# A change to a kernel

A Trainium2 kernel in raw Bass. Each change is traced through the code before it is run; then its result is given, and at the end why.

## The inputs

From the reference program:

~~~python
D_MODEL = 1024
BATCH = 1
SEQ = 1024
DEPTH = 1
DEC_BATCH = 8
DEC_SEQ = 8
PAST_LEN = 1024
PAGE_SIZE = 128
N_HEADS = 8
QK_NOPE = 64
QK_ROPE = 32
V_HEAD = 64
Q_RANK = 384
KV_RANK = 256
MLA_WIDTH = N_HEADS * V_HEAD
QK_SCALE = (QK_NOPE + QK_ROPE) ** -0.5
ROPE_BASE = 10000.0
Q_BLOCK = 128
N_GROUPS = 8
GROUP_DIM = 64
GMLP_WIDTH = N_GROUPS * GROUP_DIM
CHUNK = 128
OFF_KV = Q_RANK
OFF_KR = OFF_KV + KV_RANK
OFF_G = OFF_KR + QK_ROPE
IN_COLS = OFF_G + 2 * GMLP_WIDTH
MIX_WIDTH = MLA_WIDTH + GMLP_WIDTH
D_FF = -(-8 * D_MODEL // (3 * 256)) * 256
EPS = 1e-6
kernel_name = "hymba_mla_gmlp_decoder_step"
_drawn_inputs = setup_inputs
def setup_inputs(seed: int = 0) -> dict:
    key = jax.random.key(seed)
    ks = iter(jax.random.split(key, 32))
    f32 = jnp.float32
    def nrm(shape, scale):
        return jax.random.normal(next(ks), shape, f32) * scale
    def gain(shape):
        return 1.0 + 0.05 * jax.random.normal(next(ks), shape, f32)
    n_pages = PAST_LEN // PAGE_SIZE
    n_used = DEC_BATCH * n_pages
    n_pool = n_used + (n_used + 3) // 4
    page_table = jax.random.permutation(next(ks), n_pool)[:n_used].reshape(DEC_BATCH, n_pages).astype(jnp.int32)
    return {
        "x_prompt": nrm((BATCH, SEQ, D_MODEL), 1.0),
        "x_sample": nrm((DEC_BATCH, DEC_SEQ, D_MODEL), 1.0),
        "cache_ckv": nrm((DEPTH, n_pool, PAGE_SIZE, KV_RANK), 1.0),
        "cache_krope": nrm((DEPTH, n_pool, PAGE_SIZE, QK_ROPE), 1.0),
        "page_table": page_table,
        "norm1_g": gain((DEPTH, D_MODEL)),
        "w_in": nrm((DEPTH, D_MODEL, IN_COLS), D_MODEL ** -0.5),
        "q_norm_g": gain((DEPTH, Q_RANK)),
        "w_q_up": nrm((DEPTH, Q_RANK, N_HEADS * (QK_NOPE + QK_ROPE)), Q_RANK ** -0.5),
        "kv_norm_g": gain((DEPTH, KV_RANK)),
        "w_uk": nrm((DEPTH, KV_RANK, N_HEADS, QK_NOPE), KV_RANK ** -0.5),
        "w_uv": nrm((DEPTH, KV_RANK, N_HEADS, V_HEAD), KV_RANK ** -0.5),
        "v_norm_g": gain((DEPTH, GMLP_WIDTH)),
        "v_norm_b": nrm((DEPTH, GMLP_WIDTH), 0.02),
        "w_spatial": nrm((DEPTH, N_GROUPS, CHUNK, CHUNK), CHUNK ** -0.5),
        "b_spatial": 1.0 + nrm((DEPTH, N_GROUPS, CHUNK), 0.1),
        "out_norm_mla_g": gain((DEPTH, MLA_WIDTH)),
        "out_norm_gmlp_g": gain((DEPTH, GMLP_WIDTH)),
        "w_out": nrm((DEPTH, MIX_WIDTH, D_MODEL), MIX_WIDTH ** -0.5),
        "norm2_g": gain((DEPTH, D_MODEL)),
        "w_gate": nrm((DEPTH, D_MODEL, D_FF), D_MODEL ** -0.5),
        "w_up": nrm((DEPTH, D_MODEL, D_FF), D_MODEL ** -0.5),
        "w_down": nrm((DEPTH, D_FF, D_MODEL), D_FF ** -0.5),
        "final_norm_g": gain((D_MODEL,)),
    }
def setup_inputs(seed=0):
    import zlib
    import numpy as np
    out = dict(_drawn_inputs(seed))
    spreads = {}
    factors = {'v_norm_b': 2.873}
    for name, (base, spread) in spreads.items():
        noise = np.random.default_rng([zlib.crc32(name.encode()), seed]).standard_normal(out[name].shape)
        drawn = base * np.exp(spread * noise) if base else spread * noise
        out[name] = __import__('jax').numpy.asarray(drawn.astype(out[name].dtype))
    for name, factor in factors.items():
        out[name] = (out[name] * factor).astype(out[name].dtype)
    return out
~~~

## The kernel

This version passes the check below. Parts that the changes do not touch are left out, as marked.

~~~python
from contextlib import ExitStack
import concourse.bass as bass
from concourse import mybir
F32 = mybir.dt.float32
F32R = mybir.dt.float32r
I32 = mybir.dt.int32
ALU = mybir.AluOpType
ACT = mybir.ActivationFunctionType
AX = mybir.AxisListType
P = 128
D = 1024
SEQ = 1024
NB, TS = 8, 8
NS = NB * TS
T = SEQ + NS
KD = D // P
H = 8
NOPE, ROPE, VH = 64, 32, 64
QK = NOPE + ROPE
QR, KVR = 384, 256
KQ, KC = QR // P, KVR // P
G, GD = 8, 64
GW = G * GD
KG = GW // P
FF = 2816
NF = FF // P
PAGES, PAGE, POOL = 8, 128, 80
EPS = 1e-6
SCALE = QK ** -0.5
CH = [(0, 384), (384, 384), (768, 320)]
NC = len(CH)
# ... lines 32 to 36 left out
J_N5 = J_N4 + NC
NT = 9
# ... lines 39 to 44 left out
N_V, N_SP, N_U, N_IN = 0, 4, 5, 9
N_HEAD = N_IN + KQ + KC + 1
N_OUT = N_HEAD + 2 * PAIRS
# ... lines 48 to 53 stand in the diff
def offsets(n):
    return [*range(0, n - P + 1, P)] + ([n - P] if n % P else [])
def tr_count(u):
# ... lines 57 to 64 left out
def build(nc, d):
    ctx = ExitStack()
    with ctx:
        class Region:
            def __init__(self, start, end=None):
                self.start, self.here, self.end = start, start, end
            def put(self, name, shape, dt=F32):
                n = 4
                for s in shape[1:]:
                    n *= s
                t = nc.alloc_sbuf_tensor_at(name, shape, dt, offset=self.here)
                self.here += (n + 31) // 32 * 32
                assert self.end is None or self.here <= self.end, name
                return t
        small = Region((nc.sbuf_base + 63) // 64 * 64)
        ident = small.put("ident", [P, P])
        ones = small.put("ones", [P, P])
# ... lines 82 to 92 left out
        g2, gf = small.put("g2", [P, KD]), small.put("gf", [P, KD])
        bs, bs8 = small.put("bs", [P, G]), small.put("bs8", [NS, G])
        pages = small.put("pages", [1, NB * PAGES], I32)
        mhalf = small.put("mhalf", [P, 1])
# ... lines 97 to 99 left out
        ve, rv, ssq = (small.put(n, [P, 4]) for n in ("ve", "rv", "ssq"))
        mx, nmx, sm, rsm = (small.put(n, [P, 4]) for n in ("mx", "nmx", "sm", "rsm"))
        A0 = (small.here + 63) // 64 * 64
        B0 = A0 + 8 * T * KD + 1024
# ... lines 104 to 114 left out
        ut = reg.put("ut", [P, 2, GW])
# ... lines 116 to 122 left out
        vH = reg.put("vH", [P, NT, GW], F32R)
# ... lines 124 to 145 left out
        kH, kL = reg.put("kH", [P, 2, SEQ], F32R), reg.put("kL", [P, 2, SEQ], F32R)
        qH, qL = reg.put("qH", [P, 2, SEQ], F32R), reg.put("qL", [P, 2, SEQ], F32R)
# ... lines 148 to 150 left out
        kr = reg.put("kr", [P, T])
        qt_ = reg.put("qt", [P, 3, 384])
        qs = reg.put("qs", [P, NB, H, TS])
        reg = Region(A0, KR0)
        cp1, cp2 = reg.put("cp1", [P, PAGES, REC]), reg.put("cp2", [P, PAGES, REC])
        assert reg.here == A0 + 4 * 8 * SEQ
        cpr = Region(C0 + 4 * KG * T, W0).put("cpr", [P, CB, PAGES, PAGE])
        sp = reg.put("sprob", [NS, 2, NEW + NS])
        reg = Region(B0, PT0)
# ... lines 160 to 162 left out
        reg = Region(PT0, PT1)
# ... lines 164 to 166 left out
        ukT = Region(R0).put("ukT", [NOPE, H, KVR])
        reg = Region(A0, B0)
        mH, mL = reg.put("mH", [P, 2 * KG, T], F32R), reg.put("mL", [P, 2 * KG, T], F32R)
        sq2 = Region(B0).put("sq2", [P, 3, T])
# ... lines 171 to 177 stand in the diff
        acH, acL = reg.put("acH", [P, 2, T], F32R), reg.put("acL", [P, 2, T], F32R)
        st, av = reg.put("st", [P, 2, 384]), reg.put("av", [P, 2, 384])
        htmp = reg.put("htmp", [P, 4, 384])
        ps = ctx.enter_context(nc.psum_tensor("ps", [P, 8, 512], F32))
        psf = ps[:, :, :].rearrange("p b n -> p (b n)")
        def v_tile(t):
            return vf[:, t, :] if t < NT - 1 else vs[0:NS, :]
        def sem(name):
            return ctx.enter_context(nc.semaphore(name))
        ld_norm1, ld_const, ld_cs, ld_uk, ld_uv = (
            sem(n) for n in ("ld_norm1", "ld_const", "ld_cs", "ld_uk", "ld_uv"))
        ld_x = [sem(f"ld_x{c}") for c in range(len(CH1))]
        ld_x2 = [sem(f"ld_x2_{j}") for j in range(4)]
        raw_full = [sem(f"raw_full{s}") for s in range(2)]
        cp_full = [sem(f"cp_full{s}") for s in range(CB)]
        out_v, out_ckv, out_kr, out_y = sem("out_v"), sem("out_ckv"), sem("out_kr"), sem("out_y")
        made, made_r, sp_masked, split_seen, split_hi, split_lo = (
            sem(n) for n in ("made", "made_r", "sp_masked", "split_seen", "split_hi", "split_lo"))
        nm_sq, nm_sum, nm_pick, nm_column, nm_mean, nm_pow, nm_diag, nm_spread = (
            sem("nm_" + n) for n in ("sq", "sum", "pick", "column", "mean", "pow", "diag", "spread"))
        n1_x, n1_hi, n1_lo = (sem("n1_" + n) for n in ("x", "hi", "lo"))
        v_ready, v_gelu, v_b1, v_b2, v_ve, v_rv, v_n1, v_n2, v_fin, v_hi, v_lo = (
            sem("v_" + n) for n in ("ready", "gelu", "b1", "b2", "ve", "rv", "n1", "n2", "fin", "hi", "lo"))
        sp_ready, sp_free = sem("sp_ready"), sem("sp_free")
        u_ready, u_gelu, u_g, u_sq, u_ve, u_rv, u_gn, u_tr, u_out = (
            sem("u_" + n) for n in ("ready", "gelu", "g", "sq", "ve", "rv", "gn", "tr", "out"))
        z_ready, z_free = sem("z_ready"), sem("z_free")
        kr_a, kr_ok, kr_hi, kr_lo = sem("kr_a"), sem("kr_ok"), sem("kr_hi"), sem("kr_lo")
        n2_x, n2_hi, n2_lo = (sem("n2_" + n) for n in ("x", "hi", "lo"))
        gen_ready, gen_free, gen_hi = sem("gen_ready"), sem("gen_free"), sem("gen_hi")
        q_nope, q_cos, q_rope, q_hi, q_lo, q_s = (
            sem("q_" + n) for n in ("nope", "cos", "rope", "hi", "lo", "s"))
        vg_ready, vg_hi, vg_free = sem("vg_ready"), sem("vg_hi"), sem("vg_free")
        s_ready, s_mx, s_nm, s_exp, s_rc, s_pn, s_pd = (
            sem("s_" + n) for n in ("ready", "mx", "nm", "exp", "rc", "pn", "pd"))
        t_ready, t_hi, t_free, pv_x, o_free = (sem(n) for n in ("t_ready", "t_hi", "t_free", "pv_x", "o_free"))
        q4_ready, q4_e = sem("q4_ready"), sem("q4_e")
        s4_ready, s4_mk, s4_mx, s4_nm, s4_exp, s4_rc, s4_n = (
            sem("s4_" + n) for n in ("ready", "mk", "mx", "nm", "exp", "rc", "n"))
        t4_ready, t4_a, t4_b, pv4, o4, a4, a4_e = (
            sem(n) for n in ("t4_ready", "t4_a", "t4_b", "pv4", "o4", "a4", "a4_e"))
        n3_x = sem("n3_x")
        m_hi, m_lo, w_ready, w_free = sem("m_hi"), sem("m_lo"), sem("w_ready"), sem("w_free")
        n4_sq, n4_added = sem("n4_sq"), sem("n4_added")
# ... lines 222 to 228 stand in the diff
        CONST = 16 * len(const_loads)
        def gw(t, j):
# ... lines 231 to 233 left out
        def _(sp_):
            def piece(n, src, width=1024):
                if n >= 2:
                    sp_.wait_ge(split_lo, n - 1)
# ... lines 238 to 257 left out
            sp_.wait_ge(v_fin, NT)
            sp_.dma_start(d["v_out"], vs[0:NS, :]).then_inc(out_v, 16)
            sp_.dma_start(cs[:, :], d["cs"]).then_inc(ld_cs, 16)
            for m in range(KQ + KC + 1):
                piece(N_IN + m, d["w_in"][m])
            for p in range(PAIRS):
                piece(N_HEAD + 2 * p, d["w_qk"][p])
                piece(N_HEAD + 2 * p + 1, d["w_uv"][p], KC * P)
                if p == 0:
                    sp_.wait_ge(n2_x, KQ * NC + KC * NC)
                    sp_.dma_start(d["ckv_out"], ckv[:, :, :]).then_inc(out_ckv, 16)
                    sp_.wait_ge(kr_ok, NC)
                    sp_.dma_start(d["kr_out"], kr[NOPE:QK, :]).then_inc(out_kr, 16)
            for m in range(2):
                piece(N_OUT + m, d["w_out"][m])
            def fetch(b, latents, ropes):
                for j in range(PAGES):
# ... lines 275 to 279 left out
                    if ropes:
                        src = d["cache_r"][bass.ds(page, 1), :, :].rearrange("a p n -> (a p) n")
                        sp_.dma_start(cpr[NOPE:QK, b % CB, j, :], src).then_inc(cp_full[b % CB], 16)
# ... lines 283 to 303 left out
            with sp_.Fori(0, NF // 2) as i:
                for j in range(BODY):
                    n = N_FF + j
                    sp_.wait_ge(split_lo, BODY * i + (n - 1))
                    src = d["w_ff"][bass.ds(BODY * i + j, 1), :, :].rearrange("a p n -> (a p) n")
                    sp_.dma_start(raw[:, n % 2, :], src).then_inc(raw_full[n % 2], 16)
            for c, (c0, n) in enumerate(CH):
                for k in (0, KD // 2):
                    half = slice(k, k + KD // 2)
                    sp_.wait_ge(n5_x, KD * c + k + KD // 2)
                    sp_.dma_start(d["y"][:, half, c0:c0 + n], x2[:, half, c0:c0 + n]).then_inc(out_y, 16)
# ... lines 315 to 319 left out
        def _(pool):
            def split(n, hi, lo, width=1024, turns=0, i=0):
# ... lines 322 to 325 left out
                pool.tensor_scalar(hi, r, 1.0, 0.0, ALU.mult, ALU.add).then_inc(split_hi, 1)
                if lo is not None:
                    pool.wait_ge(split_hi, n + 1 + turns * i)
                    pool.tensor_tensor(lo, r, hi, ALU.subtract).then_inc(split_lo, 1)
            def power(j):
                pool.wait_ge(nm_mean, j + 1)
                pool.tensor_tensor(rt[:, j % 4, :], ms[:, j % 4, :], mhalf[:, :].broadcast_to((P, 3)),
                                   ALU.pow).then_inc(nm_pow, 1)
# ... lines 334 to 339 left out
            pool.memset(ones[:, :], 1.0).then_inc(made, 1)
            pool.memset(mhalf[:, :], -0.5).then_inc(made, 1)
# ... lines 342 to 349 left out
            def spatial_weights():
# ... lines 351 to 355 left out
                pool.affine_select(out=wbd[:, :, :], in_=wbd[:, :, :], compare_op=ALU.is_ge, fill=0.0, base=0,
                                   pattern=[[0, G], [1, NS]], channel_multiplier=-1).then_inc(sp_masked, 1)
# ... lines 358 to 371 stand in the diff
                    spatial_weights()
                elif t in U_SPLITS:
# ... lines 374 to 378 left out
            for t in range(NT):
                m, s = rows(t), t % 4
                pool.wait_ge(u_ve, t + 1)
                pool.tensor_tensor(rv[0:m, s:s + 1], ve[0:m, s:s + 1], mhalf[0:m, :], ALU.pow).then_inc(u_rv, 1)
# ... lines 383 to 385 left out
            pool.wait_ge(u_sq, NT)
            pool.wait_ge(u_g, NT)
            pool.wait_ge(out_v, 16)
            in_piece(1)
            for m in range(2, KQ + KC + 1):
                pool.wait_ge(z_ready, NC * (m - 1))
                in_piece(m)
                if m >= KQ + KC - 1:
                    for j in range(NC):
                        power(J_N2 + NC * (m - KQ - KC + 1) + j)
            def head_pieces(p):
                if p < 2:
                    pool.wait_ge(z_ready, NC * (KQ + KC + 1 if p else KQ + KC))
                else:
                    pool.wait_ge(gen_ready, GEN * (p - 1))
                split(N_HEAD + 2 * p, wH[p % 2][:, :], wL[p % 2][:, :])
# ... lines 402 to 404 left out
                split(N_HEAD + 2 * p + 1, uvH[:, :, :].rearrange(flat), uvL[:, :, :].rearrange(flat), KC * P)
            def query_lo(p):
                for hh in range(2):
                    for c, (c0, n) in enumerate(CH):
                        j = 2 * NC * p + NC * hh + c
                        n = min(n, SEQ - c0)
                        pool.wait_ge(q_hi, j + 1)
                        pool.tensor_tensor(qL[0:QK, hh, c0:c0 + n], qt_[0:QK, j % 3, 0:n],
                                           qH[0:QK, hh, c0:c0 + n], ALU.subtract).then_inc(q_lo, 1)
            def normalise(u):
                for qi in range(3):
                    r, qt = 4 * u + qi, 4 * (u % 2) + qi
                    n = P * (qt + 1)
                    row = prob[:, prob_at(qt):prob_at(qt) + n]
                    pool.wait_ge(s_rc, r + 1)
# ... lines 420 to 425 stand in the diff
            for u in range(UNITS):
                p = u // 4
# ... lines 428 to 463 left out
            def h2_lows():
                for c, (c0, n) in list(enumerate(CH))[1:]:
                    power(J_N4 + c)
                    for k in range(KD):
                        j = KD * c + k
                        pool.wait_ge(h2_hi, j + 1)
                        pool.tensor_tensor(h2L[:, k, c0:c0 + n], htmp[:, j % 4, 0:n], h2H[:, k, c0:c0 + n],
                                           ALU.subtract).then_inc(h2_lo, 1)
# ... lines 472 to 477 left out
        def _(pe):
# ... lines 479 to 482 left out
            def sum_squares(j, bank, sq, k, n):
                pe.wait_ge(nm_sq, j + 1)
                for kk in range(k):
                    last = nc.tensor.matmul(ps[:, bank, 0:n], ones[:, :], sq[:, kk, 0:n], start=kk == 0,
                                            stop=kk == k - 1)
                last.then_inc(nm_sum, 1)
            def spread(j, bank, n):
                pe.wait_ge(nm_diag, j + 1)
                for i, o in enumerate(offsets(n)):
                    last = nc.tensor.matmul(ps[:, bank, o:o + P], ones[:, :], diag[:, i, :],
                                            start=True, stop=True)
                last.then_inc(nm_spread, 1)
# ... lines 495 to 501 left out
            for t in range(NT):
# ... lines 503 to 508 left out
                if t >= 4:
                    pe.wait_ge(v_gelu, t - 3)
                cols = slice(P * t, P * t + m)
                for k in range(KD):
                    if t == 0 and k % 2 == 0:
                        pe.wait_ge(split_lo, N_V + k // 2 + 1)
# ... lines 515 to 524 left out
            def spatial():
                pe.wait_ge(split_lo, N_U)
                pe.wait_ge(v_lo, NT - 1)
                for g in range(G):
# ... lines 529 to 535 left out
                    mm3(out, spH[:, g, :], spL[:, g, :], vH[:, 0:8, cols], vL[:, 0:8, cols],
                        True, True).then_inc(sp_ready, 1)
                pe.wait_ge(v_fin, NT)
                pe.wait_ge(sp_masked, 2)
                pe.wait_ge(sp_free, 5)
                for g in range(G):
# ... lines 542 to 553 stand in the diff
                            pe.wait_ge(split_lo, N_U + k // 2 + 1)
                        last = mm3(ps[0:m, b, :], hH[:, k, cols], hL[:, k, cols], uwH[:, k, :], uwL[:, k, :],
                                   k == 0, k == KD - 1)
# ... lines 557 to 559 left out
                if t >= 2:
                    w = t - 2
                    m, b = rows(w), 5 + w % 2
# ... lines 563 to 571 left out
            pe.wait_ge(u_gelu, NT)
            sums = {9: (0,), 10: (1,), 11: (2,), 15: (3, 4), 16: (5,)}
            spreads = {10: (0,), 11: (1,), 12: (2,), 16: (3, 4), 17: (5,)}
            for m in range(KQ + KC + 1):
                pe.wait_ge(split_lo, N_IN + m + 1)
                s = m % 2
                for c, (c0, n) in enumerate(CH):
# ... lines 579 to 585 left out
                    last.then_inc(z_ready, 1)
                    for j in spreads.get(q, ()):
                        spread(J_N2 + j, 4 + j % NC, CH[j % NC][1])
                    for j in sums.get(q, ()):
                        if j == 0:
                            pe.wait_ge(u_out, NT)
                        elif j >= NC:
                            pe.wait_ge(n2_x, KQ * (j - NC + 1))
                        sum_squares(J_N2 + j, 4 + j % NC, sq1[:, j % 3, :, :], KQ if j < NC else KC,
                                    CH[j % NC][1])
            def query_key(p, i):
                s = p % 2
                if i == 0:
                    pe.wait_ge(split_lo, N_HEAD + 2 * p + 1)
                    if p == 0:
                        pe.wait_ge(n2_lo, 2 * NC)
                        pe.wait_ge(z_free, NC * (KQ + KC))
# ... lines 603 to 633 left out
            def score(u, qi):
                p, hh, blk = u // 4, u // 2 % 2, u % 2
# ... lines 636 to 776 left out
            def sum_x2():
                pe.wait_ge(n4_added, KD - 2)
                pe.wait_ge(nm_sq, J_N4 + NC)
                for c, (c0, n) in enumerate(CH):
                    for i in range(2):
                        last = nc.tensor.matmul(ps[:, 4 + c, 0:n], ones[:, :], sq2[:, 2 * i, c0:c0 + n],
                                                start=i == 0, stop=i == 1)
                last.then_inc(nm_sum, NC)
            for m in range(KD):
                s = m % 2
                pe.wait_ge(split_lo, N_OUT + m + 1)
                for c, (c0, n) in enumerate(CH):
# ... lines 789 to 793 left out
                    elif q == 1:
                        spread(J_N3 + NC - 1, 6, CH[NC - 1][1])
                    for j, k in enumerate(MIXED):
                        if m == 0:
                            pe.wait_ge(m_lo, 2 * KG * c + j + 1)
                        w = slice(P * k, P * k + P)
                        last = mm3(ps[:, q % 4, 0:n], wH[s][:, w], wL[s][:, w], mH[:, k, c0:c0 + n],
# ... lines 801 to 806 stand in the diff
                    for c, (c0, n) in enumerate(CH):
                        q = NC * s + c
                        g0 = 2 * (q % 2)
                        if first and s == 0:
                            spread(J_N4 + c, 4 + c, n)
                        if first and q < 2:
                            pe.wait_ge(w_free, NC * KD)
                        else:
                            pe.wait_ge(f_act, 2 * NC * i + (q - 1))
                        for hi, lo, b in ((wH, wL, g0), (upH, upL, g0 + 1)):
                            if first and s == 0 and b > g0:
                                pe.wait_ge(split_lo, N_FF + 2)
                            for k in range(KD):
# ... lines 820 to 822 left out
                                last = mm3(ps[:, b, 0:n], hi[s][:, w], lo[s][:, w], h2H[:, k, c0:c0 + n],
                                           h2L[:, k, c0:c0 + n], k == 0, k == KD - 1)
                        last.then_inc(gu_ready, 1)
                pe.wait_ge(split_lo, N_FF + BODY + BODY * i)
                for c, (c0, n) in enumerate(CH):
                    pe.wait_ge(f_lo, 2 * NC * i + (NC + c + 1))
                    for m in range(KD):
# ... lines 830 to 832 left out
                        else:
                            pe.wait_ge(y_free, NC * KD * i + (r - 3))
                        w = slice(P * m, P * m + P)
                        for s in range(2):
# ... lines 837 to 855 stand in the diff
                return nc.scalar.activation(out, x, ACT.Copy, scale=scale)
            def squares(j, out, x):
                nc.scalar.activation(out, x, ACT.Square).then_inc(nm_sq, 1)
            def squares1(c):
                c0, n = CH1[c]
                act.wait_ge(ld_x[c], 16)
                if c:
                    act.wait_ge(nm_sum, J_N1 + c)
                squares(J_N1 + c, sq0[:, :, 0:n], x1[:, :, c0:c0 + n])
            def hi1(c):
                c0, n = CH1[c]
                for k in range(KD):
                    act.wait_ge(n1_x, KD * c + k + 1)
                    hi(hH[:, k, c0:c0 + n], x1[:, k, c0:c0 + n]).then_inc(n1_hi, 1)
# ... lines 870 to 876 left out
            for t in range(NT + 1):
                if t == 2:
                    hi1(3)
                    act.wait_ge(ld_const, CONST)
                    hi(cmaskR[:, :], cmask[:, :]).then_inc(made_r, 1)
                    hi(identR[:, :], ident[:, :]).then_inc(made_r, 1)
                if t < NT:
                    m = rows(t)
                    act.wait_ge(v_ready, t + 1)
# ... lines 886 to 894 stand in the diff
                    m = rows(t)
# ... lines 896 to 902 stand in the diff
                    act.wait_ge(u_g, w + 1)
                    nc.scalar.activation(ut[0:m, w % 2, :], mix[0:m, w, :], ACT.Square,
                                         accum_out=ssq[0:m, s:s + 1]).then_inc(u_sq, 1)
                if t >= 2:
                    w = t - 2
                    m = rows(w)
                    act.wait_ge(u_tr, w + 1)
                    hi(gT[:, :, P * w:P * w + m],
                       ps[:, 5 + w % 2, :].rearrange("p (k n) -> p k n", k=KG)[:, :, 0:m]).then_inc(u_out, 1)
            def move(q):
                c0, n = CH[q % NC]
                m = q // NC
                out = cq[:, m, c0:c0 + n] if m < KQ else ckv[:, m - KQ, c0:c0 + n]
                act.wait_ge(z_ready, q + 1)
                hi(out, ps[:, q % 4, 0:n]).then_inc(z_free, 1)
            def squares2(j):
                c0, n = CH[j % NC]
                k, x = (KQ, cq) if j < NC else (KC, ckv)
                act.wait_ge(z_free, NC * (KQ - 1) + j + 1 if j < NC else NC * (KQ + KC - 1) + j - NC + 1)
                if j >= 3:
                    act.wait_ge(nm_sum, J_N2 + j - 2)
                squares(J_N2 + j, sq1[:, j % 3, 0:k, 0:n], x[:, :, c0:c0 + n])
            def hi2(j):
                c0, n = CH[j % NC]
                act.wait_ge(n2_x, KQ * (j + 1) if j < NC else KQ * NC + KC * (j - NC + 1))
                out, x = (cqH, cq) if j < NC else (ckH, ckv)
                hi(out[:, :, c0:c0 + n], x[:, :, c0:c0 + n]).then_inc(n2_hi, 1)
            act.wait_ge(u_ready, NT)
            act.wait_ge(u_tr, NT)
# ... lines 932 to 943 left out
            for hh in range(2):
                hi(kH[NOPE:QK, hh, :], kr[NOPE:QK, 0:SEQ]).then_inc(kr_hi, 1)
# ... lines 946 to 986 left out
            def move_weighed(u):
                p, hh, blk = u // 4, u // 2 % 2, u % 2
# ... lines 989 to 1043 left out
            for b in range(NB):
# ... lines 1045 to 1047 left out
                hi(spT[:, 0:PAGES, :].rearrange("p j n -> p (j n)"), ps[:, 6, :]).then_inc(t4_a, 1)
# ... lines 1049 to 1055 left out
            hi(aT[:, :, SEQ:T], ps[:, 0, 0:KG * NS].rearrange("p (k n) -> p k n", k=KG)).then_inc(a4_e, 1)
# ... lines 1057 to 1074 left out
            def hi4(c):
                c0, n = CH[c]
                for k in range(KD):
                    j = KD * c + k
                    act.wait_ge(h2_x, j + 1)
                    hi(h2H[:, k, c0:c0 + n], htmp[:, j % 4, 0:n]).then_inc(h2_hi, 1)
            for c in range(NC - 1):
                hi4(c)
            def feed_forward(first, i):
                for q in range(2 * NC):
                    s, (c0, n) = q // NC, CH[q % NC]
                    act.wait_ge(gu_ready, 2 * NC * i + (q + 1))
                    if not (first and q < 2):
                        act.wait_ge(f_act, 2 * NC * i + (q - 1))
                    nc.scalar.activation(st[:, q % 2, 0:n], ps[:, 2 * (q % 2), 0:n], ACT.Silu).then_inc(f_silu, 1)
                    act.wait_ge(f_act, 2 * NC * i + (q + 1))
                    if not first:
                        act.wait_ge(dn_ready, NC * KD * i + (KD * (q % NC + 1) - NC * KD))
                    hi(acH[:, s, c0:c0 + n], av[:, q % 2, 0:n]).then_inc(f_hi, 1)
                    if first and q == 0:
                        hi4(NC - 1)
            feed_forward(True, 0)
# ... lines 1097 to 1106 stand in the diff
                return nc.vector.scalar_tensor_tensor(out, x, gain, factor, ALU.mult, ALU.mult)
            def factors(j, bank, width, n):
                full, k = n // P, len(offsets(n))
                dve.wait_ge(nm_sum, j + 1)
                if j:
                    dve.wait_ge(nm_spread, j)
                last = nc.vector.tensor_tensor(diag[:, 0:full, :],
                                               ps[:, bank, 0:full * P].rearrange("p (i n) -> p i n", n=P),
                                               ident[:, :].unsqueeze(1).broadcast_to((P, full, P)), ALU.mult)
                if k > full:
                    last = nc.vector.tensor_tensor(diag[:, full, :], ps[:, bank, n - P:n], ident[:, :], ALU.mult)
                last.then_inc(nm_pick, 1)
                dve.wait_ge(nm_pick, j + 1)
                nc.vector.tensor_reduce(sums[:, 0:k], diag[:, 0:k, :], AX.X, ALU.add).then_inc(nm_column, 1)
                dve.wait_ge(nm_column, j + 1)
                nc.vector.tensor_scalar(ms[:, j % 4, 0:k], sums[:, 0:k], 1.0 / width, EPS,
                                        ALU.mult, ALU.add).then_inc(nm_mean, 1)
                dve.wait_ge(nm_pow, j + 1)
                nc.vector.tensor_tensor(diag[:, 0:k, :], ident[:, :].unsqueeze(1).broadcast_to((P, k, P)),
                                        rt[:, j % 4, 0:k].unsqueeze(2).broadcast_to((P, k, P)),
                                        ALU.mult).then_inc(nm_diag, 1)
            dve.wait_ge(ld_norm1, 32)
            dve.wait_ge(made, 3)
            def norm1(c):
                c0, n = CH1[c]
                factors(J_N1 + c, 4 + c, D, n)
                dve.wait_ge(nm_spread, J_N1 + c + 1)
                for k in range(KD + 1):
                    if k < KD:
                        x = x1[:, k, c0:c0 + n]
                        scaled(x, x, g1[:, k:k + 1], ps[:, 4 + c, 0:n]).then_inc(n1_x, 1)
                    if k:
                        dve.wait_ge(n1_hi, KD * c + k)
                        nc.vector.tensor_tensor(hL[:, k - 1, c0:c0 + n], x1[:, k - 1, c0:c0 + n],
                                                hH[:, k - 1, c0:c0 + n], ALU.subtract).then_inc(n1_lo, 1)
            def v_weights_lo(j):
                dve.wait_ge(split_hi, N_V + j + 1)
                nc.vector.tensor_tensor(gw(vwL, j), raw[:, (N_V + j) % 2, :], gw(vwH, j),
                                        ALU.subtract).then_inc(split_lo, 1)
# ... lines 1146 to 1152 left out
            for t in range(NT + 1):
                if t == 2:
                    norm1(3)
                if t < NT:
                    m, s = rows(t), t % 2
                    dve.wait_ge(v_gelu, t + 1)
                    nc.vector.bn_stats(stat6[0:m, s, :], v_tile(t)).then_inc(v_b1, 1)
# ... lines 1160 to 1162 left out
                    nc.vector.tensor_scalar(ve[0:m, t % 4:t % 4 + 1], mv[0:m, s, 1:2], EPS, None,
                                            ALU.add).then_inc(v_ve, 1)
                if t >= 1:
                    w = t - 1
                    m, x = rows(w), v_tile(w)
                    dve.wait_ge(v_rv, w + 1)
# ... lines 1169 to 1173 left out
                    nc.vector.tensor_tensor(x, x, vgb[0:m, 1, :], ALU.add).then_inc(v_fin, 1)
# ... lines 1175 to 1184 left out
            for t in range(NT + 1):
                if t < NT:
                    m = rows(t)
                    dve.wait_ge(u_gelu, t + 1)
                    nc.vector.tensor_tensor(mix[0:m, t, :], ut[0:m, t % 2, :], mix[0:m, t, :],
                                            ALU.mult).then_inc(u_g, 1)
                if t >= 1:
                    w = t - 1
                    m, s = rows(w), slice(w % 4, w % 4 + 1)
                    dve.wait_ge(u_sq, w + 1)
                    nc.vector.tensor_scalar(ve[0:m, s], ssq[0:m, s], 1.0 / GW, EPS, ALU.mult,
                                            ALU.add).then_inc(u_ve, 1)
                    dve.wait_ge(u_rv, w + 1)
                    nc.vector.tensor_scalar(mix[0:m, w, :], mix[0:m, w, :], rv[0:m, s], None,
                                            ALU.mult).then_inc(u_gn, 1)
            def norm2(j):
# ... lines 1201 to 1206 stand in the diff
                    scaled(x, x, g_[:, k:k + 1], ps[:, 4 + j % NC, 0:n]).then_inc(n2_x, 1)
            def low2(j):
# ... lines 1209 to 1211 left out
                nc.vector.tensor_tensor(lo[:, :, c0:c0 + n], x[:, :, c0:c0 + n], h[:, :, c0:c0 + n],
                                        ALU.subtract).then_inc(n2_lo, 1)
            for j in range(NC):
# ... lines 1215 to 1225 stand in the diff
                                        ALU.mult).then_inc(kr_a, 1)
                if c:
                    dve.wait_ge(kr_ok, c)
                nc.vector.tensor_tensor(qr2[NOPE:QK, 0:n], ps[QK:P, b, 0:n], cs[QK:P, cols],
                                        ALU.mult).then_inc(kr_a, 1)
                dve.wait_ge(kr_a, 2 * c + 2)
# ... lines 1232 to 1242 stand in the diff
                    j = 2 * NC * p + i - 2
                    c0, n = CH[(i - 2) % NC]
                    cols = slice(c0, c0 + n)
                    x = qt_[NOPE:QK, j % 3, 0:n]
# ... lines 1247 to 1249 left out
                    nc.vector.tensor_tensor(x, ps[NOPE:QK, i % 4, 0:n], cs[NOPE:QK, cols],
# ... lines 1251 to 1256 left out
                    nc.vector.tensor_tensor(qr2[NOPE:QK, 0:n], ps[QK:P, i % 4, 0:n], cs[QK:P, cols],
# ... lines 1258 to 1260 left out
                    nc.vector.tensor_tensor(x, x, qr2[NOPE:QK, 0:n], ALU.add).then_inc(q_rope, 1)
                else:
                    c0 = 512 * i
                    for hh in range(2):
                        dve.wait_ge(gen_hi, 4 * p + 2 * i + hh + 1)
# ... lines 1266 to 1269 left out
            def move_values(p):
                flat = "p x n -> p (x n)"
                for j in range(2):
                    dve.wait_ge(vg_hi, 2 * p + j + 1)
                    nc.vector.tensor_tensor(hvL[:, 4 * j:4 * j + 4, :].rearrange(flat), ps[:, 4 + j, :],
                                            hvH[:, 4 * j:4 * j + 4, :].rearrange(flat),
                                            ALU.subtract).then_inc(vg_free, 1)
# ... lines 1277 to 1376 left out
            for c, (c0, n) in enumerate(CH):
                for j, k in enumerate(MIXED):
# ... lines 1379 to 1384 left out
                    nc.vector.scalar_tensor_tensor(mL[:, k, c0:c0 + n], x[:, k % KG, c0:c0 + n],
                                                   gain[:, k % KG:k % KG + 1], mH[:, k, c0:c0 + n],
                                                   ALU.mult, ALU.subtract).then_inc(m_lo, 1)
            for m in range(KD):
                dve.wait_ge(ld_x2[m // 2], 16)
                for c, (c0, n) in enumerate(CH):
                    q = NC * m + c
                    x = x2[:, m, c0:c0 + n]
                    dve.wait_ge(w_ready, q + 1)
                    nc.vector.tensor_tensor(x, x, ps[:, q % 4, 0:n], ALU.add).then_inc(w_free, 1)
            def norm4(c):
                c0, n = CH[c]
                factors(J_N4 + c, 4 + c, D, n)
                dve.wait_ge(nm_spread, J_N4 + c + 1)
                dve.wait_ge(w_free, NC * KD)
                for k in range(KD + 1):
                    j = KD * c + k
                    if k < KD:
                        if j >= 4:
                            dve.wait_ge(h2_lo, j - 3)
                        scaled(htmp[:, j % 4, 0:n], x2[:, k, c0:c0 + n], g2[:, k:k + 1],
                               ps[:, 4 + c, 0:n]).then_inc(h2_x, 1)
                    if c == 0 and k:
                        dve.wait_ge(h2_hi, k)
                        nc.vector.tensor_tensor(h2L[:, k - 1, 0:n], htmp[:, (k - 1) % 4, 0:n],
# ... lines 1410 to 1415 stand in the diff
                    a = av[:, q % 2, 0:n]
                    dve.wait_ge(f_silu, 2 * NC * i + (q + 1))
                    if not (first and q < 2):
                        dve.wait_ge(f_lo, 2 * NC * i + (q - 1))
                    nc.vector.tensor_tensor(a, st[:, q % 2, 0:n], ps[:, 2 * (q % 2) + 1, 0:n],
                                            ALU.mult).then_inc(f_act, 1)
                    dve.wait_ge(f_hi, 2 * NC * i + (q + 1))
                    nc.vector.tensor_tensor(acL[:, s, c0:c0 + n], a, acH[:, s, c0:c0 + n],
                                            ALU.subtract).then_inc(f_lo, 1)
                    if first and q == 0:
                        norm4(NC - 1)
                for c, (c0, n) in enumerate(CH):
                    for m in range(KD):
                        r = KD * c + m
# ... lines 1430 to 1449 stand in the diff
    m = w.shape[1] // step
    return w.reshape(k, P, m, step).transpose(2, 1, 0, 3).reshape(m, P, k * step)
def kernel(**inputs):
# ... lines 1453 to 1457 left out
    x = np.concatenate([a["x_prompt"].reshape(SEQ, D), a["x_sample"].reshape(NS, D)])
# ... lines 1459 to 1467 left out
    k_tile = np.concatenate([np.zeros((D, NOPE), f), k_rope, k_rope[:, half:], k_rope[:, :half]], 1)
# ... lines 1469 to 1502 left out
    arr["gf"] = _by_tile(a["final_norm_g"], KD)
# ... lines 1504 to 1507 left out
    cs[NOPE:QK] = np.tile(np.cos(ang), (2, 1))
# ... lines 1509 to 1533 left out
~~~

## The check

Each version is built for the chip and then run in the instruction-level simulator with its race detector on. The run must end, and the outputs must be finite and agree with the reference within bounds. A version can fail by a data race, a semaphore race, a deadlock, NaN or inf, wrong values, a read of memory that it has not written, or a refusal by the build. The simulator fills memory that was never written with NaN and refuses most reads of bytes that still belong to an earlier tile.

## Change 1, to the kernel above

~~~diff
--- before.py
+++ after.py
@@ -48,6 +48,7 @@
 N_FF = N_OUT + KD
 MIXED = [*range(KG, 2 * KG), *range(KG)]
 U_SPLITS = (3, 5, 7, 8)
+SUM_LAG = 3
 BODY = 6
 def rows(t):
     return P if t < NT - 1 else NS
@@ -171,7 +172,7 @@
         x2 = Region(C0, W0).put("x2", [P, KD, T])
         reg = Region(B0, C0)
         h2H, h2L = reg.put("h2H", [P, KD, T], F32R), reg.put("h2L", [P, KD, T], F32R)
-        sq3 = Region(B0).put("sq3", [P, 2, KD, 384])
+        sq3 = Region(B0).put("sq3", [P, 8, 384])
         reg = Region(A0, B0)
         upH, upL, dnH, dnL = ([reg.put(f"{n}{s}", [P, 1024], F32R) for s in range(2)]
                               for n in ("upH", "upL", "dnH", "dnL"))
@@ -222,7 +223,7 @@
         h2_x, h2_hi, h2_lo = sem("h2_x"), sem("h2_hi"), sem("h2_lo")
         gu_ready, f_silu, f_act, f_hi, f_lo, dn_ready, y_free = (
             sem(n) for n in ("gu_ready", "f_silu", "f_act", "f_hi", "f_lo", "dn_ready", "y_free"))
-        n5_x = sem("n5_x")
+        n5_sq, n5_add, n5_x = sem("n5_sq"), sem("n5_add"), sem("n5_x")
         const_loads = [(vgb, "vgb"), (wbd, "wbd"), (bs, "bs"), (bs8, "bs8"),
                        (gq, "gq"), (gkv, "gkv"), (cmask, "cmask"), (smask, "smask"),
                        (g_mla, "g_mla"), (g_gmlp, "g_gmlp"), (g2, "g2"), (gf, "gf"), (pages, "pages")]
@@ -358,14 +359,16 @@
                 pool.wait_ge(sp_masked, 2)
                 flat = "p g i -> p (g i)"
                 split(N_SP, spH[:, :, :].rearrange(flat), spL[:, :, :].rearrange(flat))
-            for t in range(NT):
-                m, s = rows(t), t % 4
-                pool.wait_ge(v_ve, t + 1)
-                pool.tensor_tensor(rv[0:m, s:s + 1], ve[0:m, s:s + 1], mhalf[0:m, :], ALU.pow).then_inc(v_rv, 1)
+            for t in range(NT + 1):
+                if t < NT:
+                    m, s = rows(t), t % 4
+                    pool.wait_ge(v_ve, t + 1)
+                    pool.tensor_tensor(rv[0:m, s:s + 1], ve[0:m, s:s + 1], mhalf[0:m, :],
+                                       ALU.pow).then_inc(v_rv, 1)
                 if t == 1:
                     power(J_N1 + 3)
-                if t >= 1:
-                    w = t - 1
+                if t >= 2:
+                    w = t - 2
                     pool.wait_ge(v_hi, w + 1)
                     pool.tensor_tensor(vL[:, w, :], vf[:, w, :], vH[:, w, :], ALU.subtract).then_inc(v_lo, 1)
                 if t == 2:
@@ -420,6 +423,11 @@
                     pool.tensor_tensor(row, row, rsm[:, r % 4:r % 4 + 1].broadcast_to((P, n)),
                                        ALU.mult).then_inc(s_pn, 1)
             head_pieces(0)
+            pool.wait_ge(split_lo, N_HEAD + 2)
+            pool.wait_ge(kr_hi, 2)
+            pool.tensor_tensor(kL[NOPE:QK, 1, :], kr[NOPE:QK, 0:SEQ], kH[NOPE:QK, 1, :],
+                               ALU.subtract).then_inc(kr_lo, 1)
+            pool.wait_ge(kr_lo, 2)
             query_lo(0)
             head_pieces(1)
             normalise(0)
@@ -542,12 +550,13 @@
                     last = nc.tensor.matmul(ps[0:NS, 4, GD * g:GD * g + GD], wbd[:, g, :],
                                             vs[0:NS, GD * g:GD * g + GD], start=True, stop=True)
                 last.then_inc(sp_ready, 1)
-            pe.wait_ge(v_gelu, NT)
             for t in range(NT + 2):
                 if t < NT:
-                    m, b = rows(t), t % 4
+                    m, b = rows(t), (t + 1) % 4
                     if t >= 4:
                         pe.wait_ge(u_gelu, t - 3)
+                    else:
+                        pe.wait_ge(v_gelu, NT - 3 + t)
                     cols = slice(P * t, P * t + m)
                     for k in range(KD):
                         if t == 0 and k % 2 == 0:
@@ -801,6 +810,15 @@
                                    mL[:, k, c0:c0 + n], j == 0, j == 2 * KG - 1)
                     last.then_inc(w_ready, 1)
             sum_x2()
+            def sum_y(r):
+                c, m = r // KD, r % KD
+                n = CH[c][1]
+                pe.wait_ge(n5_sq, r + 1)
+                if r == 0:
+                    pe.wait_ge(f_act, NC * NF)
+                last = nc.tensor.matmul(ps[:, c, 0:n], ones[:, :], sq3[:, r % 8, 0:n], start=m == 0,
+                                        stop=m == KD - 1)
+                last.then_inc(*((nm_sum, 1) if m == KD - 1 else (n5_add, 1)))
             def feed_forward(first, i, last_turn=False):
                 for s in range(2):
                     pe.wait_ge(split_lo, N_FF + 2 * s + (1 if first and s == 0 else 2) + BODY * i)
@@ -837,19 +855,17 @@
                             last = mm3(ps[:, 4 + r % 4, 0:n], dnH[s][:, w], dnL[s][:, w], acH[:, s, c0:c0 + n],
                                        acL[:, s, c0:c0 + n], s == 0, s == 1)
                         last.then_inc(dn_ready, 1)
-                        if last_turn and c == NC - 1 and m == KD // 2:
-                            spread(J_N5, 0, CH[0][1])
+                        if last_turn and r >= SUM_LAG:
+                            sum_y(r - SUM_LAG)
                     if last_turn and c:
-                        if c == 1:
-                            pe.wait_ge(f_act, NC * NF)
-                        sum_squares(J_N5 + c - 1, c - 1, sq3[:, (c - 1) % 2, :, :], KD, CH[c - 1][1])
+                        spread(J_N5 + c - 1, c - 1, CH[c - 1][1])
             feed_forward(True, 0)
             with pe.Fori(1, NF // 2 - 1) as i:
                 feed_forward(False, i)
             feed_forward(False, NF // 2 - 1, last_turn=True)
-            spread(J_N5 + 1, 1, CH[1][1])
-            sum_squares(J_N5 + 2, 2, sq3[:, 0, :, :], KD, CH[2][1])
-            spread(J_N5 + 2, 2, CH[2][1])
+            for r in range(NC * KD - SUM_LAG, NC * KD):
+                sum_y(r)
+            spread(J_N5 + NC - 1, NC - 1, CH[NC - 1][1])
         @block.scalar
         def _(act):
             def hi(out, x, scale=1.0):
@@ -886,9 +902,9 @@
                     if t == 3:
                         act.wait_ge(nm_sum, J_N1 + len(CH1))
                     nc.scalar.activation(v_tile(t), ps[0:m, t % 4, :], ACT.Gelu).then_inc(v_gelu, 1)
-                if 1 <= t < NT:
-                    act.wait_ge(v_fin, t)
-                    hi(vH[:, t - 1, :], v_tile(t - 1)).then_inc(v_hi, 1)
+                if t >= 2:
+                    act.wait_ge(v_fin, t - 1)
+                    hi(vH[:, t - 2, :], v_tile(t - 2)).then_inc(v_hi, 1)
             act.wait_ge(v_lo, NT - 1)
             for t in range(NT + 2):
                 if t < NT:
@@ -896,7 +912,7 @@
                     act.wait_ge(u_ready, t + 1)
                     if t >= 2:
                         act.wait_ge(u_sq, t - 1)
-                    nc.scalar.activation(ut[0:m, t % 2, :], ps[0:m, t % 4, :], ACT.Gelu).then_inc(u_gelu, 1)
+                    nc.scalar.activation(ut[0:m, t % 2, :], ps[0:m, (t + 1) % 4, :], ACT.Gelu).then_inc(u_gelu, 1)
                 if 1 <= t <= NT:
                     w = t - 1
                     m, s = rows(w), w % 4
@@ -1097,10 +1113,15 @@
             with act.Fori(1, NF // 2) as i:
                 feed_forward(False, i)
             for c, (c0, n) in enumerate(CH):
-                act.wait_ge(y_free, NC * KD * (NF // 2 - 1) + KD * (c + 1))
-                if c >= 2:
-                    act.wait_ge(nm_sum, J_N5 + c - 1)
-                squares(J_N5 + c, sq3[:, c % 2, :, 0:n], x2[:, :, c0:c0 + n])
+                for m in range(KD):
+                    r = KD * c + m
+                    act.wait_ge(y_free, NC * KD * (NF // 2 - 1) + r + 1)
+                    if r >= 8:
+                        if m < KD - 1:
+                            act.wait_ge(n5_add, (KD - 1) * (c - 1) + m + 1)
+                        else:
+                            act.wait_ge(nm_sum, J_N5 + c)
+                    nc.scalar.activation(sq3[:, r % 8, 0:n], x2[:, m, c0:c0 + n], ACT.Square).then_inc(n5_sq, 1)
         @block.vector
         def _(dve):
             def scaled(out, x, gain, factor):
@@ -1201,6 +1222,11 @@
                 c0, n = CH[j % NC]
                 k_, x_, g_, out = (KQ, cq, gq, (cqH, cqL)) if j < NC else (KC, ckv, gkv, (ckH, ckL))
                 factors(J_N2 + j, 4 + j % NC, QR if j < NC else KVR, n)
+                if j == 2 * NC - 1:
+                    dve.wait_ge(ld_cs, 16)
+                    dve.wait_ge(z_ready, NC * (KQ + KC + 1))
+                    for c in range(NC - 1):
+                        rope_key(c)
                 dve.wait_ge(nm_spread, J_N2 + j + 1)
                 for k in range(k_):
                     x = x_[:, k, c0:c0 + n]
@@ -1215,11 +1241,8 @@
                 norm2(j)
             for j in range(NC):
                 low2(j)
-            for j in range(NC, 2 * NC):
-                norm2(j)
-            dve.wait_ge(ld_cs, 16)
-            dve.wait_ge(z_ready, NC * (KQ + KC + 1))
-            for c, (c0, n) in enumerate(CH):
+            def rope_key(c):
+                c0, n = CH[c]
                 b = (NC * (KQ + KC) + c) % 4
                 cols = slice(c0, c0 + n)
                 nc.vector.tensor_tensor(kr[NOPE:QK, cols], ps[NOPE:QK, b, 0:n], cs[NOPE:QK, cols],
@@ -1232,11 +1255,13 @@
                 nc.vector.tensor_tensor(kr[NOPE:QK, cols], kr[NOPE:QK, cols], qr2[NOPE:QK, 0:n],
                                         ALU.add).then_inc(kr_ok, 1)
             for j in range(NC, 2 * NC):
+                norm2(j)
+            for j in range(NC, 2 * NC):
                 low2(j)
-            for hh in range(2):
-                dve.wait_ge(kr_hi, hh + 1)
-                nc.vector.tensor_tensor(kL[NOPE:QK, hh, :], kr[NOPE:QK, 0:SEQ], kH[NOPE:QK, hh, :],
-                                        ALU.subtract).then_inc(kr_lo, 1)
+            rope_key(NC - 1)
+            dve.wait_ge(kr_hi, 1)
+            nc.vector.tensor_tensor(kL[NOPE:QK, 0, :], kr[NOPE:QK, 0:SEQ], kH[NOPE:QK, 0, :],
+                                    ALU.subtract).then_inc(kr_lo, 1)
             def move_gen(p, i):
                 dve.wait_ge(gen_ready, GEN * p + i + 1)
                 if i >= 2:
@@ -1410,6 +1435,12 @@
                                                 h2H[:, k - 1, 0:n], ALU.subtract).then_inc(h2_lo, 1)
             for c in range(NC - 1):
                 norm4(c)
+            def scale_y(c, k):
+                c0, n = CH[c]
+                if k == 0:
+                    dve.wait_ge(nm_spread, J_N5 + c + 1)
+                x = x2[:, k, c0:c0 + n]
+                scaled(x, x, gf[:, k:k + 1], ps[:, c, 0:n]).then_inc(n5_x, 1)
             def feed_forward(first, i, last_turn=False):
                 for q in range(2 * NC):
                     s, (c0, n) = q // NC, CH[q % NC]
@@ -1430,20 +1461,23 @@
                         x = x2[:, m, c0:c0 + n]
                         dve.wait_ge(dn_ready, NC * KD * i + (r + 1))
                         nc.vector.tensor_tensor(x, x, ps[:, 4 + r % 4, 0:n], ALU.add).then_inc(y_free, 1)
-                    if last_turn and c == 1:
-                        factors(J_N5, 0, D, CH[0][1])
+                        if last_turn:
+                            if c and m == SUM_LAG:
+                                factors(J_N5 + c - 1, c - 1, D, CH[c - 1][1])
+                            if c == NC - 1:
+                                scale_y(0, m)
             feed_forward(True, 0)
             with dve.Fori(1, NF // 2 - 1) as i:
                 feed_forward(False, i)
             feed_forward(False, NF // 2 - 1, last_turn=True)
             dve.wait_ge(y_free, NC * KD * (NF // 2))
-            for c, (c0, n) in enumerate(CH):
-                dve.wait_ge(nm_spread, J_N5 + c + 1)
-                if c + 1 < NC:
-                    factors(J_N5 + c + 1, c + 1, D, CH[c + 1][1])
-                for k in range(KD):
-                    x = x2[:, k, c0:c0 + n]
-                    scaled(x, x, gf[:, k:k + 1], ps[:, c, 0:n]).then_inc(n5_x, 1)
+            for k in range(KD // 2):
+                scale_y(1, k)
+            factors(J_N5 + 2, 2, D, CH[2][1])
+            for k in range(KD // 2, KD):
+                scale_y(1, k)
+            for k in range(KD):
+                scale_y(2, k)
 def _by_tile(v, k):
     return v.reshape(k, P).T
 def _pieces(w, k, step=P):
~~~

### Trace

1. Hunks in order.
- `SUM_LAG = 3` added.
- `sq3` becomes [P, 8, 384] at B0, over `h2H`.
- New semaphores `n5_sq`, `n5_add`.
- Pool v loop runs to NT; `vL[:, w]` lags two trips (`v_hi`, `v_lo`).
- Pool writes `kL[NOPE:QK, 1]` after `head_pieces(0)` (`split_lo`, `kr_hi`, `kr_lo`).
- PE u loop: bank `(t + 1) % 4`; the `v_gelu >= NT` wait becomes per trip.
- PE `sum_y(r)`: banks 0 to 2, `sq3`, `n5_sq`, `f_act`, `nm_sum`, `n5_add`.
- PE last turn: `sum_y(r - 3)` and `spread` moved.
- ACT `vH` lags two trips; u Gelu reads bank `(t + 1) % 4`.
- ACT final squares per (c, m).
- DVE `rope_key(0)`, `rope_key(1)` inside `norm2(5)`; `rope_key(2)` after `low2`; `kL` head 0 only.
- DVE `scale_y` and `factors` inside and after the last turn (`x2`, `n5_x`).

2. v loop. Before, ACT wrote `vH` for w = 0..7 (t = 1..8); now t = 2..9 gives w = 0..7, waiting `v_fin >= w + 1`. Pool formerly waited `v_hi >= 9` at no point, since t = 8 gave w = 7; now t = 2..9 gives w = 0..7, so `v_lo` still ends at 8 = NT - 1. Cycle? DVE `v_fin` for w needs `v_rv >= w + 1` (pool trip w) and follows `v_gelu >= w + 2`. Pool trip w + 2 waits `v_hi >= w + 1`, from ACT trip w + 2, after Gelu of w + 2, which needs only PE. No loop. The pool trip t = 9 is not 2 and not in `U_SPLITS`, so it adds no split.

3. u banks. v tile t sits in bank t % 4. u trip 0 writes bank 1, last used by v tile 5, and waits `v_gelu >= 6`; trip 1 bank 2, tile 6, waits 7; trip 2 bank 3, tile 7, waits 8; trip 3 bank 0, tile 8, waits 9. Each matches. Trip 4 reuses bank 1 after `u_gelu >= 1`; trip 8 bank 1 after `u_gelu >= 5`, the read of trip 4. ACT reads the same rotated bank. After the loop `pe.wait_ge(u_gelu, NT)` stands. The banks of `spatial()` (lines 529 to 535) are left out.

4. Pool `kL` head 1. Operands are SBUF, partitions 64 to 95 for all three. `kH` is covered by `kr_hi >= 2`; `kr` by ACT's reads behind those increments (ACT's wait on `kr_ok` is in left-out lines). `kr_lo` now has two incrementers; pool waits for 2, which needs both. Other waiters on `kr_lo` are left out. `split_lo >= N_HEAD + 2` waits for the pool's own pieces of `head_pieces(0)`: split N_HEAD + 1 brings the count to N_HEAD + 2. Cycle? `kr_hi` needs `rope_key(2)` on DVE after `low2(3..5)`, and `norm2(5)` needs pool `power(J_N2 + 5)`, issued at m = 5 before `head_pieces(0)`. PE `query_key(0, 0)` waits `n2_lo >= 6`, given before `rope_key(2)`. No loop.

5. `rope_key` banks: b = (15 + c) % 4 = 3, 0, 1. `rope_key(0)` and `(1)` wait `z_ready >= 18`. PE gives the 18th at q = 17 before `spread(J_N2 + 5)`, so no wait on DVE blocks it: `spread(J_N2+3)`, `(+4)` at q = 16 need `nm_diag` from `factors` 3 and 4, which precede. `rope_key` is defined before `norm2(5)` is called. `kr_a >= 2c + 2` and `kr_ok >= c` keep order 0, 1, 2. Suspicion: `rope_key(2)` now reads bank 1 after `n2_lo` reaches 6, so does PE `query_key(0, ·)` write bank 1 while DVE reads it? Formerly `n2_lo >= 6` covered all three rope reads, since `low2(3..5)` followed them. Now it covers only banks 3 and 0. PE's printed waits at p = 0, i = 0 are `split_lo`, `n2_lo >= 2 * NC`, `z_free >= 15`; none covers bank 1. `move_gen` reads `ps[..., i % 4]` for i >= 2, so trip i writes bank i % 4 there; trips 0 and 1 and their waits stand in lines 603 to 633, left out. The diff adds no PE wait on `kr_ok`. In `move_gen` the i < 2 branch handles keys at `c0 = 512 * i`; by the same rotation i = 1 would use bank 1.

6. Does another chain close step 5? The pool's new wait comes after `head_pieces(0)`, so `split_lo >= N_HEAD + 1` carries no rope information. For i >= 4 a reuse wait on `gen_free` would follow DVE order, but i = 1 is a first use in pair 0. On the printed lines nothing orders the PE write of bank 1 after DVE's read in `rope_key(2)`: the lost cover of `n2_lo` is not replaced.

7. `sq3` over `h2H`. ACT square r waits `y_free >= 240 + r + 1`; that follows `dn_ready` of the last turn, which follows `f_lo >= 60 + 4`, behind `gu_ready` 64 only for c = 0. The matmuls for q = 4, 5 read `h2H`, but they precede the down matmul on PE, and matmuls complete in program order, as the Trainium skill, TensorE page, states. The old code squared chunk 0 on the same chain with 248. ACT itself also waited `gu_ready >= 66` in its loop. Closed by that wait.

8. `sq3` slot reuse. r = 8 (c = 1, m = 0) waits `n5_add >= 1`, sum_y(0). r = 14 waits 7, sum_y(6). r = 15 waits `nm_sum >= J_N5 + 1`, sum_y(7). r = 16 waits `n5_add >= 8`, sum_y(8). r = 23 waits `J_N5 + 2`, sum_y(15). All exact.

9. Banks 0 to 2. sum_y(0) waits `f_act >= 66`, covering Silu and product reads of banks 0 to 3. Each chunk has its own bank, `start` at m = 0. `spread(J_N5, 0)` after r = 15 overwrites bank 0 after `nm_diag`; sum_y(7) was at r = 10.

10. Last-turn cycle. DVE at c = 1, m = 3 (r = 11) calls `factors(J_N5)`, needing sum_y(7) at PE r = 10; fine. It needs pool `power(J_N5)`; lines 472 to 477 are left out. PE r = 15 waits `y_free` for r = 11, given before `factors`. At c = 2, m = 0 `scale_y(0, 0)` waits spread 0, issued before PE r = 16. `factors(J_N5 + 1)` at r = 19 needs sum_y(15) at PE r = 18 and `nm_spread >= J_N5 + 1`. PE spread 1 follows r = 23, then sum_y(21..23), then spread 2 waiting on `factors(J_N5 + 2)`, which waits `nm_sum >= J_N5 + 3`. No loop.

11. `x2` hazards. `scale_y(0, m)` overwrites chunk 0 after spread 0, behind sum_y(7), behind `n5_sq >= 8`; all squares of chunk 0 and their `y_free` waits are covered. Chunks 1 and 2 alike. `n5_x` counts 8, 16, 24 in chunk order, as the store waits need. DVE reads bank 0 while PE writes 4 to 7, 1, 2; bank 1 read after spread 1 while PE writes bank 2.

12. Weighing. Counts, slots and cycles close everywhere except step 5. There the move of `rope_key(2)` behind `low2` drops the order that `n2_lo >= 6` gave between DVE's read of bank 1 and PE's next writes in `query_key`, and no printed wait replaces it. A wait in the left-out lines could close it; on the printed lines the forecast is a PSUM data race on bank 1.

Verdict before the run: it fails with a data race (chance of passing: 42 in 100).

### Result

The version passed the check.

## Why change 1 passed

A near version failed with a data race:

~~~text
RaceCondition: Serialization hazard (Pool instruction with Q7 core 4 reading SBUF partitions 64-79 then Pool instruction with Q7 core 0 reading SBUF partitions 64-79): the earlier instruction is Pool instruction #76 and engine Pool is only synchronized with Pool instructions through #75 when the current instruction issues; two Q7 cores both reading, or both writing, the same 16 SBUF partitions at the same time can corrupt data and hang the Pool engine (seen on trn2 hardware). Make the Pool engine wait for the earlier instruction's completion before it issues the current one.
Earlier instruction:
[cut]
~~~

From that version to this one:

~~~diff
--- before.py
+++ after.py
@@ -424,7 +424,9 @@
                                        ALU.mult).then_inc(s_pn, 1)
             head_pieces(0)
+            pool.wait_ge(split_lo, N_HEAD + 2)
             pool.wait_ge(kr_hi, 2)
             pool.tensor_tensor(kL[NOPE:QK, 1, :], kr[NOPE:QK, 0:SEQ], kH[NOPE:QK, 1, :],
                                ALU.subtract).then_inc(kr_lo, 1)
+            pool.wait_ge(kr_lo, 2)
             query_lo(0)
             head_pieces(1)
~~~

The riskiest new access is the Pool subtraction into `kL[NOPE:QK, 1, :]`. Its operands start at partition 64, so Q7 core 0 serves partitions 64-79. Its neighbours start at partition 0 (likely for the split, whose `r` is not printed), where core 4 serves those partitions.

The rule comes from the message: two Q7 cores reading, or writing, the same 16 partitions at once can corrupt data and hang Pool, so the earlier instruction must complete first. The Trainium skill, GPSIMD Engine Reference, states that consecutive Pool instructions are no barrier between cores.

The message gives core 4 first, then core 0. Instruction #76 is likely `pool.tensor_tensor(lo, r, hi, ALU.subtract)` of split `N_HEAD + 1`, and #75 likely the high half, which the `split_hi` wait covers. The wait on `kr_hi` says nothing about instruction #76. `pool.wait_ge(split_lo, N_HEAD + 2)` closes the gap, since split n brings `split_lo` to n + 1.

`pool.wait_ge(kr_lo, 2)` guards the reverse pair, because `query_lo(0)` works on `0:QK` from partition 0. Reaching 2 needs both increments, so it includes Pool's own. No run that removes only this wait is shown.

The race detector reported no race on bank 1. The simulator pass settles nothing about the chip.

The trace in hindsight. Step 5 assumed "by the same rotation i = 1 would use bank 1". The printed `ps[NOPE:QK, i % 4, 0:n]` belongs to the `i >= 2` branch only; no printed line gives the bank of key trips 0 and 1, or the PE waits of trip 1. Step 6 then turned "On the printed lines nothing orders the PE write" into a fault, and step 12 ranked it first. The loss of the `n2_lo` cover is real, but it was an open question, not a finding. What closes it is not printed.

Step 4 read `split_lo >= N_HEAD + 2` only as a count and `kr_lo >= 2` only as needing both increments. It noted partitions 64 to 95 without comparing them with the neighbours on Pool. Two Pool waits on Pool's own increments, around the one instruction whose operands start at `NOPE`, showed the real risk and its closure. The counts in steps 2, 3 and 7 to 11 hold on recount. Step 2 was wrong that the Gelu "needs only PE": ACT first passes its earlier `v_fin` waits and, at t = 2, the `n1_x` waits of `hi1(3)`, both given by DVE. These point to earlier work, so there is still no loop.

To carry over. When a change adds a Pool compute instruction whose operands start at a different partition from its Pool neighbours, check for a wait on the previous instruction's completion before it and on its own completion after it. A suspected PSUM race whose bank and waits are not visible stays an open question.
